# A change to a kernel

A Trainium2 kernel in Tile for eight cores. Each change is traced through the code before it is run; then its result is given, and at the end why.

## The inputs

From the reference program:

~~~python
D_MODEL = 1024
BATCH = 1
SEQ = 256
DEPTH = 2
DEC_BATCH = 1
DEC_SEQ = 1024
PAST_LEN = 512
GRID_W = 64
D_MIX = 2 * D_MODEL
A_INNER = D_MIX // 2
A_HEAD_DIM = 64
A_HEADS = A_INNER // A_HEAD_DIM
A_GROUPS = 4
A_HPG = A_HEADS // A_GROUPS
A_D_STATE = 128
A_GN = A_GROUPS * A_D_STATE
A_CONV = 4
A_CONV_CH = A_INNER + 2 * A_GN
A_CHUNK = 128
A_IN = A_INNER + A_CONV_CH + 2 * A_HEADS
B_CH = D_MIX // 2
B_CONV = 31
B_IN = 3 * B_CH
L0_IN = A_IN + B_IN
L0_OUT = A_INNER + B_CH
C_WIDTH = D_MIX
C_GROUPS = 16
C_GROUP_DIM = C_WIDTH // C_GROUPS
C_CHUNK = 128
L1_IN = 3 * C_WIDTH
ALPHA = (2 * DEPTH) ** 0.25
BETA = (8 * DEPTH) ** -0.25
LN_EPS = 1e-5
RMS_EPS = 1e-5
POS_BASE = 10000.0
kernel_name = "hybrid_ssd_conformer_gmlp_diffusion_step"
_first_inputs = setup_float32
_narrow_inputs = setup_float32
~~~

The reference program's inputs, by name, type and shape, before any split over the cores:

~~~text
x_prompt: bfloat16 [1, 256, 1024]
x_sample: bfloat16 [1, 1024, 1024]
state_ssd_fwd_l0: bfloat16 [1, 16, 64, 128]
state_ssd_bwd_l0: bfloat16 [1, 16, 64, 128]
c: bfloat16 [1, 1024]
c_ctx: bfloat16 [1024]
ada_w_l0: bfloat16 [1024, 3072]
ada_b_l0: bfloat16 [3072]
w_in_l0: bfloat16 [1024, 6176]
a_conv_w_l0: bfloat16 [4, 2048]
a_conv_b_l0: bfloat16 [2048]
a_dt_bias_f_l0: bfloat16 [16]
a_dt_bias_b_l0: bfloat16 [16]
a_log_f_l0: bfloat16 [16]
a_log_b_l0: bfloat16 [16]
a_d_l0: bfloat16 [16]
a_norm_w_l0: bfloat16 [1024]
b_conv_w_l0: bfloat16 [31, 1024]
b_conv_b_l0: bfloat16 [1024]
b_ln_g_l0: bfloat16 [1024]
b_ln_b_l0: bfloat16 [1024]
w_out_l0: bfloat16 [2048, 1024]
ln_g_l0: bfloat16 [1024]
ln_b_l0: bfloat16 [1024]
ada_w_l1: bfloat16 [1024, 3072]
ada_b_l1: bfloat16 [3072]
w_in_l1: bfloat16 [1024, 6144]
c_ln_g_l1: bfloat16 [2048]
c_ln_b_l1: bfloat16 [2048]
c_ws_l1: bfloat16 [16, 128, 128]
c_bs_l1: bfloat16 [16, 128]
w_out_l1: bfloat16 [2048, 1024]
ln_g_l1: bfloat16 [1024]
ln_b_l1: bfloat16 [1024]
~~~

## The kernel

This version passes the check below. Parts that the changes do not touch are left out, as marked.

~~~python
import numpy as np
# ... lines 2 to 7 stand in the diff
OP = mybir.AluOpType
RG = [list(range(8))]
ALPHA = 4.0 ** 0.25
EPS = 1e-5
CORES = ("core_a", "core_b", "hbm")
def input_shard_spec():
    return {
        "ada_w_l0": (None, CORES),
        "ada_w_l1": (None, CORES),
        "ada_b_l0": (CORES,),
        "ada_b_l1": (CORES,),
        "state_ssd_fwd_l0": (None, CORES, None, None),
        "state_ssd_bwd_l0": (None, CORES, None, None),
        "a_dt_bias_f_l0": (CORES,),
# ... lines 22 to 28 left out
def _bf(a):
    import jax.numpy as jnp
    return np.asarray(jnp.asarray(a, dtype=jnp.float32).astype(jnp.bfloat16))
def _consts():
# ... lines 33 to 35 left out
    le = (i[:, None] <= i[None, :])
    ge = (i[:, None] >= i[None, :])
    eye = (i[:, None] == i[None, :])
    masks = np.concatenate([gt, lt, le, ge, eye], axis=1).astype(np.float32)
# ... lines 40 to 50 left out
def kernel(tc, ins, outs):
    nc = tc.nc
    ins = {k: v[:] for k, v in ins.items()}
    outs = [o[:] for o in outs]
    pid = nc.partition_id()
# ... lines 56 to 58 left out
    def after(inst, *prev, sync=True):
        cls = mybir.DependencyClass.Sync if sync else mybir.DependencyClass.NoSync
        for p in prev:
            if p is not None:
                tc.add_manual_dep(inst.ins, p.ins.name, mybir.DependencyInfo(cls, mybir.DependencyReason.DATA), reason="order")
    def W(name, cols, w):
        return ins[name].rearrange("(k p) n -> p k n", p=128)[:, :, cols:cols + w]
    from contextlib import ExitStack
    es = ExitStack()
    with es:
        cp = es.enter_context(tc.sbuf_pool(name="const", bufs=1))
        pp = es.enter_context(tc.psum_pool(name="ps", bufs=1))
        sp = es.enter_context(tc.sbuf_pool(name="small", bufs=2))
        t1 = es.enter_context(tc.sbuf_pool(name="tok", bufs=1))
        wop = es.enter_context(tc.sbuf_pool(name="wo", bufs=1, side="right"))
        def ps(tag="mm", shape=(128, 512), dt=F32, bufs=3):
            return pp.tile(list(shape), dt, name=tag, tag=tag, bufs=bufs)
# ... lines 76 to 82 left out
        adab = [cp.tile([1, 384], BF, name=f"adab{l}") for l in range(2)]
        crow = cp.tile([16, 128], BF, name="crow")
        masks = cp.tile([128, 5, 128], BF, name="masks")
        M_GT, M_LT, M_LE, M_GE, EYE = (masks[:, m, :] for m in range(5))
        pos = ap.tile([80, 2048], BF, name="pos")
        w0 = xp.tile([128, 8, 900], BF, name="w0")
        wsrc = ins["w_in_l0"].rearrange("(k p) n -> p k n", p=128)
        bcol = pid // 2
        offs = [3104 + pid * 128, 4128 + pid * 128, 5152 + pid * 128, 1024 + pid * 128,
                2048 + bcol * 128, 2560 + bcol * 128, pid * 128]
        def load_w0(m, eng):
            eng.dma_start(out=w0[:, :, 128 * m:128 * m + 128], in_=wsrc[:, :, bass.ds(offs[m], 128)])
        xpr = ins["x_prompt"].rearrange("o (c p) n -> p (o c) n", p=128)
        xsa = ins["x_sample"].rearrange("o (c p) n -> p (o c) n", p=128)
        xtg = [ap.tile([128, n, 1024], BF, name=f"xtok{i}") for i, n in enumerate((2, 4, 4))]
        q_ = nc.sync
        q_.dma_start(out=adaw[0][:], in_=ins["ada_w_l0"].rearrange("(k p) n -> p k n", p=128))
        nc.scalar.dma_start(out=crow[0:8, :], in_=ins["c_ctx"].rearrange("(k p) -> k p", p=128))
        nc.scalar.dma_start(out=crow[8:16, :], in_=ins["c"].rearrange("o (k p) -> (o k) p", p=128))
        nc.scalar.dma_start(out=masks[:], in_=masks_d[:, :].rearrange("p (m f) -> p m f", m=5))
        nc.scalar.dma_start(out=adab[0][:], in_=ins["ada_b_l0"].rearrange("(o n) -> o n", o=1))
        q_.dma_start(out=xtg[0][:], in_=xpr)
        load_w0(3, q_)
        ones = cp.tile([128, 128], BF, name="ones")
        nc.vector.memset(ones[:], 1.0)
        vr = cp.tile([128, 128], BF, name="vr")
        nc.vector.memset(vr[:], 0.0)
        wbr = cp.tile([32, 128], BF, name="wbr")
        nc.vector.memset(wbr[:], 0.0)
        hrow = cp.tile([1, 10], BF, name="hrow")
        brow = cp.tile([1, 256], BF, name="brow")
        st_in = l0.tile([128, 2, 128], BF, name="st_in")
        cofs = [pid * 128, 1024 + bcol * 128, 1536 + bcol * 128]
        small = []
        for j, nm in enumerate(("a_dt_bias_f_l0", "a_dt_bias_b_l0", "a_log_f_l0", "a_log_b_l0", "a_d_l0")):
            small.append((hrow[:, 2 * j:2 * j + 2], ins[nm].rearrange("(o n) -> o n", o=1)))
        for j in range(3):
            small.append((vr[32 + 4 * j:36 + 4 * j, :], ins["a_conv_w_l0"][:, bass.ds(cofs[j], 128)]))
            small.append((vr[44 + j:45 + j, :], ins["a_conv_b_l0"][bass.ds(cofs[j], 128)].rearrange("(o n) -> o n", o=1)))
        for j in range(2):
            small.append((brow[:, 128 * j:128 * j + 128], ins["a_conv_b_l0"][bass.ds(cofs[j], 128)].rearrange("(o n) -> o n", o=1)))
        small.append((vr[47:48, :], ins["b_conv_b_l0"].rearrange("(o n) -> o n", o=1)))
        for j, nm in enumerate(("b_ln_g_l0", "b_ln_b_l0", "a_norm_w_l0", "ln_g_l0", "ln_b_l0", "ln_g_l1", "ln_b_l1")):
            small.append((vr[48 + 8 * j:56 + 8 * j, :], ins[nm].rearrange("(k p) -> k p", p=128)))
        small.append((vr[104:120, :], ins["c_ln_g_l1"].rearrange("(k p) -> k p", p=128)))
        for k4 in range(8):
            nj = 4 if k4 < 7 else 3
            small.append((wbr[4 * k4:4 * k4 + 4, 0:32 * nj].rearrange("q (j c) -> q j c", c=32),
                          ins["b_conv_w_l0"][4 * k4:4 * k4 + nj, :].rearrange("j (q c) -> q j c", c=32)))
# ... lines 132 to 160 left out
        o1024 = cp.tile([128, 128], BF, name="o1024")
# ... lines 162 to 164 left out
        zrow = cp.tile([1, 512], BF, name="zrow")
# ... lines 166 to 172 left out
        def adaln(l):
            pa = ps("pcs", (128, 6), bufs=2)
# ... lines 175 to 181 left out
            with tc.collective(replica_groups=RG, stream="s0", shared_outs=[al[:]], sems=1) as cc:
                inc = cc.remote_dma_broadcast_einops(al[:], mine[:], remote_sem=cc.sems[0], repeat="R p f -> S p R f")
                cc.wait_inc(cc.sems[0], inc, acquire=[al[:]])
# ... lines 185 to 191 left out
        def evac(out, in_):
            nev[0] += 1
            if nev[0] % 2:
                return nc.vector.tensor_copy(out, in_)
            return nc.scalar.activation(out, in_, ACT.Copy)
        sh0, sc0, ga0 = ada0
        TB = ((0, 256), (256, 512), (768, 512))
        def xT(gi):
# ... lines 200 to 210 left out
            for k in range(8):
                p = ps()
                nc.tensor.matmul(p[:], pos[:, 128 * k:128 * k + 128], pos[:, 1024 + t0 - 256:1024 + t0 + 256], start=True, stop=True, skip_group_check=True)
                for q in range(n // 128):
                    nc.tensor.matmul(p[:, 128 * q:128 * q + 128], xtg[gi][:, q, 128 * k:128 * k + 128], EYE,
                                     start=False, stop=True, skip_group_check=True)
                if k % 2:
                    nc.vector.tensor_scalar(hT[:, k, t0:t0 + n], p[:], sc0[:, k, 1:2], sh0[:, k, 1:2], OP.mult, OP.add)
                else:
                    nc.scalar.activation(hT[:, k, t0:t0 + n], p[:], ACT.Identity, scale=sc0[:, k, 1:2], bias=sh0[:, k, 1:2])
        xT(0)
        pv = ps("pcs", (128, 160), BF, bufs=2)
        nc.tensor.transpose(pv[:, 0:128], vr[:], EYE)
        nc.tensor.transpose(pv[:, 128:160], wbr[:], EYE[0:32, 0:32])
        vc = cp.tile([128, 160], F32, name="vc")
        nc.vector.tensor_copy(vc[:], pv[:])
        ph = ps("pcs", (128, 10), bufs=2)
        nc.tensor.matmul(ph[:], ones[0:1, :], hrow[:], start=True, stop=True)
        hb = cp.tile([128, 10], F32, name="hb")
        nc.vector.tensor_copy(hb[:], ph[:])
        dga = xp.tile([128, 12, 128], BF, name="dga")
        for k in range(12):
            nc.gpsimd.tensor_scalar(dga[:, k, :], EYE, vc[:, 32 + k:33 + k], None, OP.mult)
        dI = l0.tile([128, 2, 128], BF, name="dI")
        for h in range(2):
            nc.gpsimd.tensor_scalar(dI[:, h, :], EYE, hb[:, 8 + h:9 + h], None, OP.mult)
        q32 = cp.tile([128, 32], BF, name="q32")
        with nc.allow_low_precision("0/1"):
            nc.vector.tensor_reduce(q32[:], EYE.rearrange("p (b t) -> p t b", b=4), mybir.AxisListType.X, OP.add)
        dgb = xp.tile([128, 8, 4, 32], BF, name="dgb")
        wbh = cp.tile([128, 32], BF, name="wbh")
        nc.vector.tensor_scalar(wbh[:], vc[:, 128:160], 0.5, None, OP.mult)
        nc.gpsimd.tensor_tensor(dgb[:].rearrange("p k q c -> p (k q) c"), wbh[:].unsqueeze(2).broadcast_to([128, 32, 32]),
                                q32[:].unsqueeze(1).broadcast_to([128, 32, 32]), OP.mult)
        x0a = t1.tile([128, 8, 160], BF, name="xa", tag="xa", bufs=1)
        def own_tokens():
            for k0 in (0, 4):
                p = ps(shape=(128, 4, 128))
                for k in range(4):
                    cs = slice(128 * (k0 + k), 128 * (k0 + k) + 128)
                    nc.tensor.matmul(p[:, k, :], xo_s[:, cs], EYE, start=True, stop=False)
                    nc.tensor.matmul(p[:, k, :], pos[:, cs], sel_o[:], start=False, stop=True)
                nc.scalar.activation(x0a[:, k0:k0 + 4, 32:160], p[:], ACT.Copy, scale=ALPHA)
            p = ps(shape=(128, 8, 32))
            for k in range(8):
                nc.tensor.matmul(p[:, k, :], xo_p[:, 128 * k:128 * k + 128], EYE[0:32, 0:32], start=True, stop=True)
            nc.scalar.activation(x0a[:, :, 0:32], p[:], ACT.Copy, scale=ALPHA)
        def proj(m, t0, n):
            p = ps()
# ... lines 260 to 272 left out
        pdt = ps("pcs", (128, 10, 4), bufs=2)
# ... lines 274 to 281 left out
        def in_proj(t0, n):
            for j in range(3):
                p = proj(3 + j, t0, n)
                evac(raw[j][:, RO(t0):RO(t0) + n], p[:, 0:n])
            for c in range(t0 // 128, (t0 + n) // 128):
                for k in range(8):
                    nc.tensor.matmul(pdt[:, c, :], hT[:, k, 128 * c:128 * c + 128], w0[:, k, 896:900], start=(k == 0), stop=False)
                nc.tensor.matmul(pdt[:, c, :], ones[0:1, :], hrow[:, 0:4], start=False, stop=True)
        def conv4(t0, n):
            for j in (1, 2):
                p = ps()
# ... lines 293 to 295 left out
                last_silu.append(nc.scalar.activation(bcT[j - 1][:, t0:t0 + n], p[:, 0:n], ACT.Silu, bias=vc[:, 44 + j:45 + j]))
            for cp2 in range(t0 // 256, (t0 + n) // 256):
                p = ps(shape=(128, 2, 256))
                for q in range(2):
                    c = 2 * cp2 + q
                    o = RO(128 * c)
                    for j in range(2):
                        for k in range(4):
                            nc.tensor.matmul(p[:, q, 128 * j:128 * j + 128], raw[j][:, o + k - 2:o + k + 126], dga[:, 4 * j + k, :], start=(k == 0), stop=False)
                        nc.tensor.matmul(p[:, q, 128 * j:128 * j + 128], ones[0:1, :], brow[:, 128 * j:128 * j + 128], start=False, stop=True)
                last_silu.append(nc.scalar.activation(xsB[:, 2 * cp2:2 * cp2 + 2, :], p[:], ACT.Silu))
# ... lines 307 to 315 left out
        after(spl, *last_silu, sync=False)
        aneg = l0.tile([128, 4], F32, name="aneg")
        ae = nc.scalar.activation(aneg[:], hb[:, 4:8], ACT.Exp)
        after(ae, spl, sync=False)
        dta = l0.tile([128, 10, 4], F32, name="dta")
        nc.vector.scalar_tensor_tensor(dta[:], dt[:], -1.0, aneg[:].unsqueeze(1).broadcast_to([128, 10, 4]), OP.mult, OP.mult)
        own_tokens()
        ada1 = adaln(1)
        ada = [ada0, ada1]
        esa.close()
        wo0 = wop.tile([128, 16, 1024], BF, name="wo", tag="wo", bufs=1)
        so0 = ins["w_out_l0"].rearrange("(k p) n -> p k n", p=128)
        so1 = ins["w_out_l1"].rearrange("(k p) n -> p k n", p=128)
        s1 = ins["w_in_l1"].rearrange("(k p) n -> p k n", p=128)
        for q in range(4):
            nc.sync.dma_start(out=wo0[:, 4 * q:4 * q + 4, :], in_=so0[:, 4 * q:4 * q + 4, :])
        for k in range(8):
# ... lines 333 to 338 stand in the diff
        nc.gpsimd.memset(upad[:, 0:16], 0.0)
        nc.gpsimd.memset(upad[:, 272:288], 0.0)
        nc.gpsimd.memset(upad[:, 1312:1332], 0.0)
        gsrc = l0.tile([128, 8, 160], BF, name="gsrc")
        usrc = l0.tile([128, 8, 160], BF, name="usrc")
        uall = l0.tile([128, 8, 160], BF, name="uall")
        gall = l0.tile([128, 8, 160], BF, name="gall")
        sz = l0.tile([128, 1280], BF, name="sz")
        def tanh_of(p, n):
            th = sp.tile([128, 512], BF, name="th")
            after(nc.scalar.activation(th[:, 0:n], p[:, 0:n], ACT.Tanh, scale=0.5), spl, sync=False)
            return th
        def zp(i):
# ... lines 352 to 354 left out
            nc.vector.scalar_tensor_tensor(sz[:, t0:t0 + n], th[:, 0:n], 1.0, p[:, 0:n], OP.add, OP.mult)
        def glu(i):
# ... lines 357 to 359 left out
            nc.vector.scalar_tensor_tensor(upad[:, UO(t0):UO(t0) + n], th[:, 0:n], 1.0, p[:, 0:n], OP.add, OP.mult)
# ... lines 361 to 364 left out
        def conv31(i):
            t0, n = TB[i]
            p = ps()
# ... lines 368 to 371 left out
            nc.scalar.activation(a2a_view(usrc, t0, n), tokv(p[:, 0:n], t0, n), ACT.Identity, bias=vc[:, 47:48])
        def gatep(i):
# ... lines 374 to 376 left out
            nc.vector.scalar_tensor_tensor(a2a_view(gsrc, t0, n), tokv(th[:, 0:n], t0, n), 1.0, tokv(p[:, 0:n], t0, n), OP.add, OP.mult)
        def a2a_u():
            with tc.collective(replica_groups=RG, stream="u", shared_outs=[uall[:], gall[:]], sems=2) as cc:
                for k, (d, s) in enumerate(((uall, usrc), (gall, gsrc))):
                    inc = cc.remote_dma_broadcast_einops(d[:], s[:], remote_sem=cc.sems[k], rearrange="R p S f -> S p R f")
                    cc.wait_inc(cc.sems[k], inc, acquire=[d[:]])
# ... lines 383 to 385 left out
        pst = ps("pcs", (128, 2, 128), BF, bufs=2)
        for d in range(2):
            nc.tensor.transpose(pst[:, d, :], st_in[:, d, :], EYE)
        H, Hb = [None, None], [None, None]
        seen = set()
        def unit(d, c):
            e_col = 127 if d == 0 else 0
            cs = slice(128 * c, 128 * c + 128)
            first, last = {0: (0, 1), 1: (1, 0)}[d], {0: (1, 9), 1: (0, 2)}[d]
            if c == (0, 1)[d]:
                H[d] = Hb[d] = None
            if c == (2, 9)[d]:
                H[d] = S_.tile([128, 128], F32, name="H", tag=f"H{d}")
                nc.vector.tensor_copy(H[d][:], pst[:, d, :])
                Hb[d] = S_.tile([128, 128], BF, name="Hb", tag=f"Hb{d}")
                nc.vector.tensor_copy(Hb[d][:], pst[:, d, :])
            rh = S_.tile([128, 2, 128], BF, name="rh", tag="rh")
            nc.gpsimd.tensor_tensor(rh[:], masks[:, 2 + d, :].unsqueeze(1).broadcast_to([128, 2, 128]),
                                    dta[:, c, 2 * d:2 * d + 2].unsqueeze(2).broadcast_to([128, 2, 128]), OP.mult)
            p = ps("le", (128, 2, 2, 128), bufs=2)
            nc.tensor.matmul(p[:, 0], M_GT if d == 0 else M_LT, rh[:], start=True, stop=True)
            nc.tensor.matmul(p[:, 1], ones[:], rh[:], start=True, stop=True)
            LE = S_.tile([128, 2, 2, 128], BF, name="LE", tag="LE")
            nc.scalar.activation(LE[:], p[:], ACT.Exp)
            pcs = ps("pcs", (128, 2, 128), bufs=2)
            nc.tensor.matmul(pcs[:, 0, :], BT[:, cs], CT[:, cs], start=True, stop=True)
            cbm = S_.tile([128, 128], BF, name="cbm", tag="cbm")
            nc.vector.tensor_tensor(cbm[:], pcs[:, 0, :], masks[:, 2 + d, :], OP.mult)
            M = S_.tile([128, 2, 128], BF, name="M", tag="M")
            nc.vector.tensor_tensor(M[:], LE[:, 0], cbm[:].unsqueeze(1).broadcast_to([128, 2, 128]), OP.mult)
            ce = S_.tile([128, 2, 128], BF, name="ce", tag="ce")
            nc.vector.tensor_tensor(ce[:], LE[:, 1], CT[:, cs].unsqueeze(1).broadcast_to([128, 2, 128]), OP.mult)
            xs_c = xsB[:, c, 0:128].rearrange("p (h f) -> p h f", h=2)
            xd = S_.tile([128, 2, 64], BF, name="xd", tag="xd")
            nc.gpsimd.tensor_tensor(xd[:], xs_c, dt[:, c, 2 * d:2 * d + 2].unsqueeze(2).broadcast_to([128, 2, 64]), OP.mult)
            need_state = not (c == last[1])
            if need_state:
                xdd = S_.tile([128, 2, 64], BF, name="xdd", tag="xdd")
                nc.vector.tensor_tensor(xdd[:], xd[:], LE[:, 0, :, e_col].unsqueeze(2).broadcast_to([128, 2, 64]), OP.mult)
                nc.tensor.matmul(pcs[:, 1, :], xsB[:, c, 128:256], xdd[:].rearrange("p h f -> p (h f)"), start=True, stop=True)
            py = ps("py", (128, 128), bufs=1)
            second = c in seen
            seen.add(c)
            if second:
                nc.tensor.matmul(py[:], EYE, ypart[:, c, :], start=True, stop=True, skip_group_check=True)
            for h in range(2):
                o = py[64 * h:64 * h + 64, :]
                mm = [(xd[:, h, :], M[:, h, :])]
                if d == 0:
                    mm.append((xsB[:, c, 64 * h:64 * h + 64], dI[:, h, :]))
                if Hb[d] is not None:
                    mm.append((Hb[d][:, 64 * h:64 * h + 64], ce[:, h, :]))
                for n_, (a, b) in enumerate(mm):
                    nc.tensor.matmul(o, a, b, start=(n_ == 0 and not second), stop=(n_ == len(mm) - 1), skip_group_check=second)
            if second:
                nc.vector.tensor_tensor(a2a_view(ysrc, 128 * c, 128), tokv(py[:], 128 * c, 128), tokv(sz[:, cs], 128 * c, 128), OP.mult)
            else:
                nc.scalar.activation(ypart[:, c, :], py[:], ACT.Copy)
            if need_state:
                Hn = S_.tile([128, 128], F32, name="H", tag=f"H{d}")
                if H[d] is None:
                    nc.vector.tensor_copy(Hn[:], pcs[:, 1, :])
                else:
                    for h in range(2):
                        hs = slice(64 * h, 64 * h + 64)
                        nc.vector.scalar_tensor_tensor(Hn[:, hs], H[d][:, hs], LE[:, 1, h, e_col:e_col + 1], pcs[:, 1, hs], OP.mult, OP.add)
                if c == last[0]:
                    nc.gpsimd.tensor_copy(hfin[:, d, :], Hn[:])
                else:
                    Hb[d] = S_.tile([128, 128], BF, name="Hb", tag=f"Hb{d}")
                    nc.vector.tensor_copy(Hb[d][:], Hn[:])
                H[d] = Hn
        zp(0)
        for (d, c) in ((0, 0), (1, 1)):
            unit(d, c)
        glu(0)
        glu(1)
        for (d, c) in ((0, 1), (1, 0)):
            unit(d, c)
        glu(2)
        shifts()
        pf = ps("pcs", (128, 2, 128), BF, bufs=2)
        for d in range(2):
# ... lines 469 to 475 stand in the diff
            for fn, i in filler[2 * s_:2 * s_ + 2]:
# ... lines 477 to 482 stand in the diff
            inc = cc.remote_dma_broadcast_einops(yall[:], ysrc[:], remote_sem=cc.sems[0], rearrange="R p S f -> S p R f")
# ... lines 484 to 510 stand in the diff
            nc.vector.tensor_scalar(y[:].bitcast(I32), v.bitcast(I32), -0.5, float(0x5f3759df), OP.mult, OP.add)
            for it in range(3):
                nc.vector.tensor_tensor(a[:], v, y[:], OP.mult)
                nc.vector.scalar_tensor_tensor(a[:], a[:], -0.5, y[:], OP.mult, OP.mult)
                if it < 2:
                    y2 = pool.tile(shp, F32, name="nwy", tag="nwy", bufs=2)
                    nc.vector.scalar_tensor_tensor(y2[:], a[:], 1.5, y[:], OP.add, OP.mult)
# ... lines 518 to 546 stand in the diff
        nc.vector.tensor_scalar(hq[:], vc[:, 48:64], 0.25, None, OP.mult)
        uth = t0p.tile([128, 8, 160], BF, name="uth")
        for b in range(8):
            nc.scalar.activation(uth[:, b, :], ub[:, b, :], ACT.Tanh, scale=hg[:, b:b + 1], bias=hg[:, 8 + b:9 + b])
            nc.vector.tensor_scalar(ub[:, b, :], ub[:, b, :], hq[:, b:b + 1], hq[:, 8 + b:9 + b], OP.mult, OP.add)
# ... lines 552 to 558 stand in the diff
            p = ps("le", (128, 2, 160), bufs=2)
            for q in range(2):
# ... lines 561 to 598 stand in the diff
        sh1, sc1, ga1 = ada[1]
        lng, lnb = vc[:, 72:80], vc[:, 80:88]
        mg = t1.tile([128, 8, 2], F32, name="mg")
        mb = t1.tile([128, 8, 2], F32, name="mb")
        nc.gpsimd.tensor_tensor(mg[:], sc1[:], lng.unsqueeze(2).broadcast_to([128, 8, 2]), OP.mult)
        nc.gpsimd.tensor_tensor(mb[:], sc1[:], lnb.unsqueeze(2).broadcast_to([128, 8, 2]), OP.mult)
# ... lines 605 to 642 stand in the diff
                nc.tensor.matmul(pvp[32 * b:32 * b + 32, :], h1[:, k, 0:32], w1[1][:, k, 512 * b:512 * b + 512], start=(k == 0), stop=(k == 7),
                                 tile_position=(0, 32 * b))
        bst = l1.tile([128, 6], F32, name="bst")
        nc.vector.bn_stats(bst[:], pvp[:])
        mvp = l1.tile([128, 2], F32, name="mvp")
        nc.vector.bn_aggr(mvp[:], bst[:])
        mm2 = l1.tile([128, 2], F32, name="mm2")
        nc.vector.tensor_copy(mm2[:, 0:1], mvp[:, 0:1])
        nc.vector.scalar_tensor_tensor(mm2[:, 1:2], mvp[:, 0:1], mvp[:, 0:1], mvp[:, 1:2], OP.mult, OP.add)
        qs = l1.tile([128, 4, 32], F32, name="qs")
        nc.vector.tensor_scalar(qs[:], q32[:].unsqueeze(1).broadcast_to([128, 4, 32]), 0.25, None, OP.mult)
        pq = ps("pcs", (128, 2), bufs=2)
        nc.tensor.matmul(pq[:], qs[:].rearrange("p b t -> p (b t)"), mm2[:], start=True, stop=True)
        mq = l1.tile([128, 2], F32, name="mq")
        nc.vector.tensor_copy(mq[:], pq[:])
        vq = l1.tile([128, 2], F32, name="vq")
        nc.vector.tensor_tensor(vq[:, 0:1], mq[:, 0:1], mq[:, 0:1], OP.mult)
        nc.vector.tensor_tensor(vq[:, 0:1], mq[:, 1:2], vq[:, 0:1], OP.subtract)
        nc.vector.tensor_scalar(vq[:, 0:1], vq[:, 0:1], 0.0, EPS, OP.max, OP.add)
        rsqrt(vq[:, 1:2], vq[:, 0:1], l1, True)
        vhp = l1.tile([128, 512], BF, name="vhp")
        nc.vector.tensor_scalar(vhp[:], pvp[:], mq[:, 0:1], vq[:, 1:2], OP.subtract, OP.mult)
        vdram = nc.dram_tensor("vprompt", [8 * 128 * 512], BF)
        vd = vdram[:]
        vmine = nc.dram_tensor("vmine", [128 * 512], BF)
        nc.sync.dma_start(out=vmine[:].rearrange("(p f) -> p f", p=128), in_=vhp[:])
# ... lines 669 to 684 stand in the diff
            pvs.append(p)
        mvs = l1.tile([128, 2], F32, name="mvs")
        nc.vector.bn_aggr(mvs[:], bs4[:].rearrange("p b s -> p (b s)"))
        rs_ = l1.tile([128, 2], F32, name="rs_")
        nc.vector.tensor_scalar(rs_[:, 1:2], mvs[:, 1:2], EPS, None, OP.add)
        rsqrt(rs_[:, 0:1], rs_[:, 1:2], l1, True)
        nc.vector.scalar_tensor_tensor(rs_[:, 1:2], mvs[:, 0:1], -1.0, rs_[:, 0:1], OP.mult, OP.mult)
        for b in range(4):
            if b % 2:
                nc.vector.tensor_scalar(vh[:, 512 * b:512 * b + 512], pvs[b][:], mvs[:, 0:1], rs_[:, 0:1], OP.subtract, OP.mult)
            else:
                nc.scalar.activation(vh[:, 512 * b:512 * b + 512], pvs[b][:], ACT.Identity, scale=rs_[:, 0:1], bias=rs_[:, 1:2])
        ug = l1.tile([128, 16, 160], BF, name="ug")
        trip = [(0, 3), (3, 3), (6, 3), (9, 3), (12, 3), (15, 1)]
        for (b0, nb) in trip:
            pg = ps("mm", (128, 3, 160))
            for b in range(nb):
                for k in range(8):
                    nc.tensor.matmul(pg[:, b, :], w1[2][:, k, 128 * (b0 + b):128 * (b0 + b) + 128], h1[:, k, :], start=(k == 0), stop=(k == 7))
            sg = sp.tile([128, 3, 160], BF, name="sg")
            nc.scalar.activation(sg[:, 0:nb, :], pg[:, 0:nb, :], ACT.Silu)
            pu = ps("mm", (128, 3, 160))
            for b in range(nb):
                for k in range(8):
                    nc.tensor.matmul(pu[:, b, :], w1[0][:, k, 128 * (b0 + b):128 * (b0 + b) + 128], h1[:, k, :], start=(k == 0), stop=(k == 7))
            nc.vector.tensor_tensor(ug[:, b0:b0 + nb, :], pu[:, 0:nb, :], sg[:, 0:nb, :], OP.mult)
        ss = l1.tile([128, 16, 160], BF, name="ss")
        for (b0, nb) in trip:
            p = ps("le", (128, 3, 160), bufs=2)
            for b in range(nb):
                gi = b0 + b
                nc.tensor.matmul(p[:, b, 32:160], vh[:, 128 * gi:128 * gi + 128], wT[:, gi, :], start=True, stop=True)
# ... lines 717 to 740 stand in the diff
~~~

## The check

Each version is built for the chip and then run in the instruction-level simulator with its race detector on. The run must end, and the outputs must be finite and agree with the reference within bounds. A version can fail by a data race, a semaphore race, a deadlock, NaN or inf, wrong values, a read of memory that it has not written, or a refusal by the build. The simulator fills memory that was never written with NaN and refuses most reads of bytes that still belong to an earlier tile. Tile gives a tile its slot at its first write; tiles of one tag take their slots in the order in which the code first writes them, while other ready work may be reordered; a deadlock over slots is found when the kernel is built.

## Change 1, to the kernel above

~~~diff
--- before.py
+++ after.py
@@ -2,6 +2,8 @@
 from concourse import mybir
 import concourse.bass as bass
 import concourse.tile as tile
+from concourse.libnrt import PhysicalAddress, logical_to_physical_core_id
+from concourse.replica_groups import get_dma_mask_from_physical
 BF = mybir.dt.bfloat16
 F32 = mybir.dt.float32
 ACT = mybir.ActivationFunctionType
@@ -333,6 +335,31 @@
             nc.vector.tensor_scalar(wo0[:, k, :], wo0[:, k, :], vc[:, 64 + k:65 + k], None, OP.mult)
         esS = ExitStack()
         S_ = esS.enter_context(tc.sbuf_pool(name="ssd", bufs=3, reuse_waits="tile"))
+        ws = S_.tile([128, 16, 128], BF, name="ws", bufs=1)
+        nc.sync.dma_start(out=ws[:], in_=ins["c_ws_l1"].rearrange("g i j -> i g j"))
+        bB = S_.tile([128, 2048], BF, name="bB", bufs=1)
+        nc.sync.dma_start(out=bB[:], in_=ins["c_ln_b_l1"].rearrange("(o n) -> o n", o=1).broadcast_to([128, 2048]))
+        bs = S_.tile([16, 128], BF, name="bs", bufs=1)
+        nc.sync.dma_start(out=bs[:], in_=ins["c_bs_l1"])
+        wT = cp.tile([128, 16, 128], BF, name="wT")
+        sb_ = cp.tile([128, 16, 160], BF, name="sbias")
+        wTp = cp.tile([128, 16, 32], BF, name="wTp")
+        poff = (pid % 4) * 32
+        def spatial_weights():
+            for q in range(2):
+                p = ps("le", (128, 8, 128), BF, bufs=2)
+                for b in range(8):
+                    nc.tensor.transpose(p[:, b, :], ws[:, 8 * q + b, :], EYE)
+                evac(wT[:, 8 * q:8 * q + 8, :], p[:])
+            nc.gpsimd.tensor_copy(wTp[:], wT[:, :, bass.ds(poff, 32)])
+            for q in range(4):
+                p = ps("pcs", (128, 4, 128), bufs=2)
+                for b in range(4):
+                    gi = 4 * q + b
+                    nc.tensor.matmul(p[:, b, :], bB[:, 128 * gi:128 * gi + 128], wT[:, gi, :], start=True, stop=False)
+                    nc.tensor.matmul(p[:, b, :], EYE[0:16, gi:gi + 1].broadcast_to([16, 128]), bs[:], start=False, stop=True)
+                evac(sb_[:, 4 * q:4 * q + 4, 32:160], p[:])
+            nc.gpsimd.tensor_copy(sb_[:, :, 0:32], sb_[:, :, bass.ds(poff + 32, 32)])
         upad = xp.tile([128, 1332], BF, name="upad")
         U4 = xp.tile([128, 4, 1328], BF, name="U4")
         UO = lambda t0: 16 + t0 if t0 < 256 else 288 + t0 - 256
@@ -469,7 +496,7 @@
             nc.tensor.transpose(pf[:, d, :], hfin[:, d, :], EYE)
         hmine = l0.tile([128, 2, 128], BF, name="hmine")
         nc.scalar.activation(hmine[:], pf[:], ACT.Copy)
-        filler = [(zp, 1), (zp, 2), (gatep, 0), (gatep, 1), (gatep, 2), (conv31, 0), (conv31, 1), (conv31, 2)]
+        filler = [(gatep, 0), (gatep, 1), (gatep, 2), (zp, 1), (zp, 2), (conv31, 0), (conv31, 1), (conv31, 2)]
         for s_ in range(8):
             unit(0, 2 + s_)
             unit(1, 9 - s_)
@@ -477,6 +504,7 @@
                 fn(i)
             if s_ == 3:
                 a2a_u()
+        spatial_weights()
         yall = l0.tile([128, 8, 160], BF, name="yall")
         hall = l0.tile([128, 8, 256], BF, name="hall")
         with tc.collective(replica_groups=RG, stream="s2", shared_outs=[yall[:], hall[:]], sems=2) as cc:
@@ -484,27 +512,22 @@
             cc.wait_inc(cc.sems[0], inc, acquire=[yall[:]])
             inc = cc.remote_dma_broadcast_einops(hall[:], hmine[:].rearrange("p d n -> p (d n)"), remote_sem=cc.sems[1], repeat="R p f -> S p R f")
             cc.wait_inc(cc.sems[1], inc, acquire=[hall[:]])
-        for d in range(2):
-            nc.sync.dma_start(out=outs[2 + d].rearrange("o h p n -> (o h p) n").rearrange("(r q) n -> q r n", q=128),
-                              in_=hall[:, :, 128 * d:128 * d + 128])
         esS.close()
         esx.close()
         t0p = es0.enter_context(tc.sbuf_pool(name="t0", bufs=1, reuse_waits="tile"))
         w1p = es.enter_context(tc.sbuf_pool(name="w1v", bufs=1, side="right", reuse_waits="tile"))
         w1 = [None] * 3
-        def load_w1(b, pool):
+        def load_w1(b, pool, behind=None):
             w1[b] = pool.tile([128, 8, 2048], BF, name=f"w1_{b}", tag=f"w1_{b}", bufs=1)
             for k in range(0, 8, 2):
-                nc.sync.dma_start(out=w1[b][:, k:k + 2, :], in_=s1[:, k:k + 2, 2048 * b:2048 * b + 2048])
+                after(nc.sync.dma_start(out=w1[b][:, k:k + 2, :], in_=s1[:, k:k + 2, 2048 * b:2048 * b + 2048]), behind)
         load_w1(1, w1p)
-        def rsqrt(out, v, pool, newton):
+        def rsqrt(out, v, pool, newton=False):
             shp = list(v.shape)
             if not newton:
                 t = pool.tile(shp, F32, name="rq", tag="rq", bufs=1)
-                i = nc.scalar.activation(t[:], v, ACT.Sqrt)
-                with nc.allow_low_precision("bf16 factor"):
-                    nc.vector.reciprocal(out, t[:])
-                return i
+                nc.scalar.activation(t[:], v, ACT.Ln)
+                return nc.scalar.activation(out, t[:], ACT.Exp, scale=-0.5)
             y = pool.tile(shp, F32, name="nwy", tag="nwy", bufs=2)
             a = pool.tile(shp, F32, name="nwa", tag="nwa", bufs=1)
             I32 = mybir.dt.int32
@@ -518,29 +541,29 @@
                     y = y2
                 else:
                     nc.vector.scalar_tensor_tensor(out, a[:], 1.5, y[:], OP.add, OP.mult)
-        def stats(src, sq, pool, newton=False):
-            p = ps("le", (128, 2, 160), bufs=2)
-            for b in range(8):
-                nc.tensor.matmul(p[:, 0, :], o1024[:], src[:, b, :], start=(b == 0), stop=(b == 7))
-            for b in range(8):
-                nc.tensor.matmul(p[:, 1, :], o1024[:], sq[:, b, :], start=(b == 0), stop=(b == 7))
-            mean = pool.tile([128, 160], F32, name="mean", tag="mean", bufs=1)
-            nc.vector.tensor_copy(mean[:], p[:, 0, :])
-            m2 = pool.tile([128, 160], F32, name="m2", tag="m2", bufs=1)
-            nc.vector.tensor_tensor(m2[:], mean[:], mean[:], OP.mult)
+        def rstd_mr(p, n, pool, newton=False):
+            m2 = pool.tile([128, n], F32, name="m2", tag="m2", bufs=1)
+            nc.scalar.activation(m2[:], p[:, 0, :], ACT.Square)
             nc.vector.tensor_tensor(m2[:], p[:, 1, :], m2[:], OP.subtract)
-            rstd = pool.tile([128, 160], BF, name="rstd", tag="rstd", bufs=1)
+            rstd = pool.tile([128, n], BF, name="rstd", tag="rstd", bufs=1)
             nc.vector.tensor_scalar(m2[:], m2[:], 0.0, EPS, OP.max, OP.add)
             rsqrt(rstd[:], m2[:], pool, newton)
-            return mean, rstd
-        def bc8(t):
-            return t[:].unsqueeze(1).broadcast_to([128, 8, 160])
+            mr = pool.tile([128, n], BF, name="mr", tag="mr", bufs=1)
+            nc.vector.tensor_tensor(mr[:], p[:, 0, :], rstd[:], OP.mult)
+            return rstd, mr
+        def bc(t, nb):
+            return t[:].unsqueeze(1).broadcast_to([128, nb, t.shape[-1]])
         usq = t0p.tile([128, 8, 160], BF, name="sq", tag="sq")
         nc.gpsimd.tensor_tensor(usq[:], uall[:], uall[:], OP.mult)
-        mean, rstd = stats(uall, usq, t0p, newton=True)
+        pst = ps("le", (128, 2, 160), bufs=2)
+        for b in range(8):
+            nc.tensor.matmul(pst[:, 0, :], o1024[:], uall[:, b, :], start=(b == 0), stop=(b == 7))
+        for b in range(8):
+            nc.tensor.matmul(pst[:, 1, :], o1024[:], usq[:, b, :], start=(b == 0), stop=(b == 7))
+        rstd, mr = rstd_mr(pst, 160, t0p, newton=True)
         ub = t0p.tile([128, 8, 160], BF, name="ub")
-        nc.vector.tensor_tensor(ub[:], uall[:], bc8(mean), OP.subtract)
-        nc.vector.tensor_tensor(ub[:], ub[:], bc8(rstd), OP.mult)
+        nc.vector.tensor_tensor(ub[:], uall[:], bc(rstd, 8), OP.mult)
+        nc.vector.tensor_tensor(ub[:], ub[:], bc(mr, 8), OP.subtract)
         hg = t0p.tile([128, 16], F32, name="hg")
         nc.vector.tensor_scalar(hg[:], vc[:, 48:64], 0.5, None, OP.mult)
         hq = t0p.tile([128, 16], F32, name="hq")
@@ -552,7 +575,8 @@
         nc.vector.tensor_tensor(ub[:], ub[:], gall[:], OP.mult)
         nc.vector.scalar_tensor_tensor(ub[:], uth[:], 1.0, ub[:], OP.add, OP.mult)
         ysq = t0p.tile([128, 8, 160], BF, name="sq", tag="sq")
-        nc.vector.tensor_tensor(ysq[:], yall[:], yall[:], OP.mult)
+        yfirst = nc.vector.tensor_tensor(ysq[:, 0:4, :], yall[:, 0:4, :], yall[:, 0:4, :], OP.mult)
+        nc.scalar.activation(ysq[:, 4:8, :], yall[:, 4:8, :], ACT.Square)
         yr = t0p.tile([128, 4, 160], BF, name="yr")
         yv = t0p.tile([128, 4, 160], F32, name="yv")
         for gg in range(2):
@@ -561,38 +585,50 @@
                 for b in range(2):
                     nc.tensor.matmul(p[:, q, :], o256[:], ysq[:, 4 * gg + 2 * q + b, :], start=(b == 0), stop=(b == 1))
             nc.vector.tensor_scalar(yv[:, 2 * gg:2 * gg + 2, :], p[:], 4 * EPS, None, OP.add)
-        rsqrt(yr[:], yv[:], t0p, False)
+        rsqrt(yr[:], yv[:], t0p)
         yn = t0p.tile([128, 8, 160], BF, name="yn")
         nc.vector.tensor_tensor(yn[:].rearrange("p (g b) t -> p g b t", g=4), yall[:].rearrange("p (g b) t -> p g b t", g=4),
                                 yr[:].unsqueeze(2).broadcast_to([128, 4, 2, 160]), OP.mult)
-        def out_ln(wo, kin, x_res, gate, pool):
-            groups = ((0, 3), (3, 3), (6, 2))
+        def out_ln(wo, kin, x_res, gate, pool, c0, n, groups, tags, newton=False):
             accs = []
             for gi, (b0, nb) in enumerate(groups):
-                p = pp.tile([128, 3, 160], F32, name="acc", tag="mm", bufs=3)
-                nc.tensor.matmul(p[:, 0:nb, :], zrow[:, 0:128], zrow[:, 0:160 * nb], start=True, stop=True, skip_group_check=True)
+                p = pp.tile([128, nb, n], F32, name="acc", tag=tags[gi][0], bufs=tags[gi][1])
+                nc.tensor.matmul(p[:], zrow[:, 0:128], zrow[:, 0:n * nb], start=True, stop=True, skip_group_check=True)
                 accs.append((p, b0, nb))
-            for ki, (kt, kk, wk) in enumerate(kin):
-                for (p, b0, nb) in accs:
+            r = pool.tile([128, 8, n], BF, name="r", tag="r", bufs=2)
+            sq = pool.tile([128, 8, n], BF, name="sq", tag="sq", bufs=1)
+            pst = ps("le", (128, 2, n), bufs=2)
+            nc.tensor.matmul(pst[:], zrow[:, 0:128], zrow[:, 0:2 * n], start=True, stop=True, skip_group_check=True)
+            h = len(kin) // 2
+            for (p, b0, nb), ks in [(a, kin[0:h]) for a in accs] + [(a, kin[h:]) for a in accs]:
+                last = ks[-1] is kin[-1]
+                for i, (kt, kk, wk) in enumerate(ks):
                     for b in range(nb):
-                        nc.tensor.matmul(p[:, b, :], wo[:, wk, 128 * (b0 + b):128 * (b0 + b) + 128], kt[:, kk, :],
-                                         start=False, stop=(ki == len(kin) - 1), skip_group_check=True)
-            r = pool.tile([128, 8, 160], BF, name="r", tag="r", bufs=1)
-            for (p, b0, nb) in accs:
+                        nc.tensor.matmul(p[:, b, :], wo[:, wk, 128 * (b0 + b):128 * (b0 + b) + 128], kt[:, kk, c0:c0 + n],
+                                         start=False, stop=(last and i == len(ks) - 1), skip_group_check=True)
+                if not last:
+                    continue
                 for b in range(nb):
                     for (a, z, cnd) in ((0, 32, 0), (32, 160, 1)):
-                        nc.vector.scalar_tensor_tensor(r[:, b0 + b, a:z], p[:, b, a:z], gate[:, b0 + b, cnd:cnd + 1], x_res[:, b0 + b, a:z], OP.mult, OP.add)
-            sq = pool.tile([128, 8, 160], BF, name="sq", tag="sq", bufs=1)
-            nc.vector.tensor_tensor(sq[:], r[:], r[:], OP.mult)
-            mean, rstd = stats(r, sq, pool)
-            nc.vector.tensor_tensor(r[:], r[:], bc8(mean), OP.subtract)
-            nc.vector.tensor_tensor(r[:], r[:], bc8(rstd), OP.mult)
-            return r
-        xh = out_ln(wo0, [(ub, k, 8 + k) for k in range(8)] + [(yn, k, k) for k in range(8)], x0a, ga0, t1)
+                        a, z = max(a, c0), min(z, c0 + n)
+                        if a < z:
+                            nc.vector.scalar_tensor_tensor(r[:, b0 + b, a - c0:z - c0], p[:, b, a - c0:z - c0], gate[:, b0 + b, cnd:cnd + 1],
+                                                           x_res[:, b0 + b, a:z], OP.mult, OP.add)
+                nc.scalar.activation(sq[:, b0:b0 + nb, :], r[:, b0:b0 + nb, :], ACT.Square)
+                for b in range(b0, b0 + nb):
+                    nc.tensor.matmul(pst[:, 0, :], o1024[:], r[:, b, :], start=False, stop=(b == 7), skip_group_check=True)
+                for b in range(b0, b0 + nb):
+                    nc.tensor.matmul(pst[:, 1, :], o1024[:], sq[:, b, :], start=False, stop=(b == 7), skip_group_check=True)
+            return (r, *rstd_mr(pst, n, pool, newton))
+        G3 = ((0, 3), (3, 3), (6, 2))
+        xh, rstd, mr = out_ln(wo0, [(ub, k, 8 + k) for k in range(8)] + [(yn, k, k) for k in range(8)], x0a, ga0, t1, 0, 160, G3, [("mm", 3)] * 3)
         es0.close()
         w1q = es.enter_context(tc.sbuf_pool(name="w1q", bufs=1, side="right", reuse_waits="tile"))
-        load_w1(2, w1q)
-        load_w1(0, w1q)
+        load_w1(2, w1q, yfirst)
+        load_w1(0, w1q, yfirst)
+        for d in range(2):
+            nc.scalar.dma_start(out=outs[2 + d].rearrange("o h p n -> (o h p) n").rearrange("(r q) n -> q r n", q=128),
+                                in_=hall[:, :, 128 * d:128 * d + 128])
         wo1 = wop.tile([128, 16, 1024], BF, name="wo", tag="wo", bufs=1)
         for q in range(4):
             nc.sync.dma_start(out=wo1[:, 4 * q:4 * q + 4, :], in_=so1[:, 4 * q:4 * q + 4, :])
@@ -605,38 +641,18 @@
         nc.gpsimd.tensor_tensor(mb[:], mb[:], sh1, OP.add)
         h1 = t1.tile([128, 8, 160], BF, name="h1")
         x1a = t1.tile([128, 8, 160], BF, name="xa", tag="xa", bufs=1)
-        for k in range(8):
-            for (a, z, cnd) in ((0, 32, 0), (32, 160, 1)):
-                nc.vector.tensor_scalar(h1[:, k, a:z], xh[:, k, a:z], mg[:, k, cnd:cnd + 1], mb[:, k, cnd:cnd + 1], OP.mult, OP.add)
+        for k0 in range(0, 8, 2):
+            ks = slice(k0, k0 + 2)
+            nc.vector.tensor_tensor(xh[:, ks, :], xh[:, ks, :], bc(rstd, 2), OP.mult)
+            nc.vector.tensor_tensor(xh[:, ks, :], xh[:, ks, :], bc(mr, 2), OP.subtract)
+            for k in (k0, k0 + 1):
+                for (a, z, cnd) in ((0, 32, 0), (32, 160, 1)):
+                    nc.vector.tensor_scalar(h1[:, k, a:z], xh[:, k, a:z], mg[:, k, cnd:cnd + 1], mb[:, k, cnd:cnd + 1], OP.mult, OP.add)
         lnga = t1.tile([128, 16], F32, name="lnga")
         nc.gpsimd.tensor_scalar(lnga[:], vc[:, 72:88], ALPHA, None, OP.mult)
         for k in range(8):
             nc.gpsimd.tensor_scalar(x1a[:, k, :], xh[:, k, :], lnga[:, k:k + 1], lnga[:, 8 + k:9 + k], OP.mult, OP.add)
         l1 = es.enter_context(tc.sbuf_pool(name="l1", bufs=1, reuse_waits="tile"))
-        ws = l1.tile([128, 16, 128], BF, name="ws", tag="a")
-        nc.scalar.dma_start(out=ws[:], in_=ins["c_ws_l1"].rearrange("g i j -> i g j"))
-        bB = l1.tile([128, 2048], BF, name="bB", tag="b")
-        nc.scalar.dma_start(out=bB[:], in_=ins["c_ln_b_l1"].rearrange("(o n) -> o n", o=1).broadcast_to([128, 2048]))
-        bs = l1.tile([1, 2048], BF, name="bs")
-        nc.scalar.dma_start(out=bs[:], in_=ins["c_bs_l1"].rearrange("g i -> (g i)").rearrange("(o n) -> o n", o=1))
-        wT = l1.tile([128, 16, 128], BF, name="wT")
-        for q in range(2):
-            p = ps("le", (128, 8, 128), BF, bufs=2)
-            for b in range(8):
-                nc.tensor.transpose(p[:, b, :], ws[:, 8 * q + b, :], EYE)
-            evac(wT[:, 8 * q:8 * q + 8, :], p[:])
-        sb_ = l1.tile([128, 16, 160], BF, name="sbias")
-        wTp = l1.tile([128, 16, 32], BF, name="wTp")
-        poff = (pid % 4) * 32
-        nc.gpsimd.tensor_copy(wTp[:], wT[:, :, bass.ds(poff, 32)])
-        for q in range(4):
-            p = ps("pcs", (128, 4, 128), bufs=2)
-            for b in range(4):
-                gi = 4 * q + b
-                nc.tensor.matmul(p[:, b, :], bB[:, 128 * gi:128 * gi + 128], wT[:, gi, :], start=True, stop=False)
-                nc.tensor.matmul(p[:, b, :], ones[0:1, :], bs[:, 128 * gi:128 * gi + 128], start=False, stop=True)
-            evac(sb_[:, 4 * q:4 * q + 4, 32:160], p[:])
-        nc.gpsimd.tensor_copy(sb_[:, :, 0:32], sb_[:, :, bass.ds(poff + 32, 32)])
         pvp = ps("py", (128, 512), bufs=1)
         for k in range(8):
             for b in range(4):
@@ -669,16 +685,16 @@
         with tc.collective(replica_groups=RG, stream="s3", shared_outs=[vd], sems=1) as cc:
             inc = cc.remote_dma_broadcast_einops(vd, vmine[:], remote_sem=cc.sems[0], repeat="R c -> S (R c)")
             cc.wait_inc(cc.sems[0], inc, acquire=[vd])
-        vp = l1.tile([128, 4, 512], BF, name="vp", tag="b")
+        vp = l1.tile([128, 4, 512], BF, name="vp")
         vview = vd.rearrange("(c r b t f) -> c r t b f", c=2, r=4, b=4, t=32)
         cidx = pid // 4
         for q in range(4):
             nc.sync.dma_start(out=vp[32 * q:32 * q + 32, :, :], in_=vview[bass.ds(cidx, 1), q].squeeze(0) if False else vview[bass.ds(cidx, 1), q].rearrange("c t b f -> (c t) b f"))
-        vh = l1.tile([128, 2048], BF, name="vh", tag="a")
+        vh = l1.tile([128, 2048], BF, name="vh")
         pvs = []
         bs4 = l1.tile([128, 4, 6], F32, name="bs4")
         for b in range(4):
-            p = ps() if b < 3 else ps("pcs", bufs=2)
+            p = ps("le" if b < 2 else "pcs", bufs=2)
             for k in range(8):
                 nc.tensor.matmul(p[:], h1[:, k, 32:160], w1[1][:, k, 512 * b:512 * b + 512], start=(k == 0), stop=(k == 7))
             nc.vector.bn_stats(bs4[:, b, :], p[:])
@@ -717,24 +733,37 @@
                 nc.tensor.matmul(p[:, b, 0:32], vp[:, gi // 4, 128 * (gi % 4):128 * (gi % 4) + 128], wTp[:, gi, :], start=True, stop=True)
                 nc.vector.scalar_tensor_tensor(ss[:, gi, :], p[:, b, :], vc[:, 104 + gi:105 + gi], sb_[:, gi, :], OP.mult, OP.add)
             nc.vector.tensor_tensor(ug[:, b0:b0 + nb, :], ug[:, b0:b0 + nb, :], ss[:, b0:b0 + nb, :], OP.mult)
-        xf = out_ln(wo1, [(ug, k, k) for k in range(16)], x1a, ga1, t1)
-        xo = l1.tile([128, 8, 160], BF, name="xo")
-        for k in range(8):
-            nc.vector.tensor_scalar(xo[:, k, :], xf[:, k, :], vc[:, 88 + k:89 + k], vc[:, 96 + k:97 + k], OP.mult, OP.add)
-        pts = ps("le", (128, 8, 128), BF, bufs=2)
-        ptp = ps("le", (128, 8, 128), BF, bufs=2)
-        for k in range(8):
-            nc.tensor.transpose(pts[:, k, :], xo[:, k, 32:160], EYE)
-            nc.tensor.transpose(ptp[0:32, k, :], xo[:, k, 0:32], EYE)
-        fs = l1.tile([128, 1024], BF, name="fs")
-        fp = l1.tile([32, 1024], BF, name="fp")
-        nc.vector.tensor_copy(fs[:], pts[:].rearrange("p k f -> p (k f)"))
-        nc.scalar.activation(fp[:], ptp[0:32].rearrange("p k f -> p (k f)"), ACT.Copy)
-        fsa = w1p.tile([128, 8, 1024], BF, name="fsa", tag="w1_1", bufs=1)
+        fsa = w1p.tile([64, 8, 1024], BF, name="fsa", tag="w1_1", bufs=1)
         fpa = w1q.tile([32, 8, 1024], BF, name="fpa", tag="w1_2", bufs=1)
-        with tc.collective(replica_groups=RG, stream="s0", shared_outs=[fsa[:], fpa[:]], sems=2) as cc:
-            for k, (d, s) in enumerate(((fpa, fp), (fsa, fs))):
-                inc = cc.remote_dma_broadcast_einops(d[:], s[:], remote_sem=cc.sems[k], repeat="R p f -> S p R f")
-                cc.wait_inc(cc.sems[k], inc, acquire=[d[:]])
-        nc.sync.dma_start(out=outs[0].rearrange("o (r p) f -> p (o r) f", r=8), in_=fpa[:])
-        nc.scalar.dma_start(out=outs[1].rearrange("o (r p) f -> p (o r) f", r=8), in_=fsa[:])
+        def finish(c0, n, dsts, tags, stream):
+            xf, rstd, mr = out_ln(wo1, [(ug, k, k) for k in range(16)], x1a, ga1, t1, c0, n, ((0, 4), (4, 4)), tags)
+            nc.vector.tensor_tensor(xf[:], xf[:], bc(rstd, 8), OP.mult)
+            nc.vector.tensor_tensor(xf[:], xf[:], bc(mr, 8), OP.subtract)
+            for k in range(8):
+                nc.vector.tensor_scalar(xf[:, k, :], xf[:, k, :], vc[:, 88 + k:89 + k], vc[:, 96 + k:97 + k], OP.mult, OP.add)
+            srcs = []
+            for i, (d, a, z, w) in enumerate(dsts):
+                pt = ps("py" if i else "le", (128, 8, 128), BF, bufs=1 if i else 2)
+                for k in range(8):
+                    nc.tensor.transpose(pt[0:z - a, k, :], xf[:, k, a - c0:z - c0], EYE)
+                f = l1.tile([z - a, 1024], BF, name=f"f{a}")
+                if i:
+                    nc.scalar.activation(f[:], pt[0:z - a].rearrange("p k f -> p (k f)"), ACT.Copy)
+                else:
+                    nc.vector.tensor_copy(f[:], pt[0:z - a].rearrange("p k f -> p (k f)"))
+                srcs.append(f)
+            with tc.collective(replica_groups=RG, stream=stream, shared_outs=[d[:] for (d, *_) in dsts], sems=len(dsts)) as cc:
+                for arm in tc.SwitchCoreId([mybir.EngineType.Pool], n=128):
+                    rank = arm.logical % 8
+                    tgt = PhysicalAddress.from_phys(logical_to_physical_core_id(arm.logical - rank, arm.node_id_4, trn_type="TRN2"), node_id=arm.node_id_4)
+                    mask = get_dma_mask_from_physical(arm.pa.phys, tgt.phys)
+                    for k, ((d, a, z, w), f) in enumerate(zip(dsts, srcs)):
+                        cc.remote_dma(d[:, rank, :], f[:], remote_sem=cc.sems[k], pid=tgt.pnc, routing_id=tgt.rid, dma_engine_mask=mask)
+                for k, (d, a, z, w) in enumerate(dsts):
+                    cc.wait_inc(cc.sems[k], 8 * bin(mask).count("1"), acquire=[d[:]])
+            for k, (d, a, z, w) in enumerate(dsts):
+                nc.sync.dma_start(out=w, in_=d[:])
+        o1 = outs[1].rearrange("o (r p) f -> p (o r) f", r=8)
+        fsb = w1q.tile([64, 8, 1024], BF, name="fsb", tag="w1_0", bufs=1)
+        finish(0, 96, [(fpa, 0, 32, outs[0].rearrange("o (r p) f -> p (o r) f", r=8)), (fsa, 32, 96, o1[0:64])], [("mm", 3)] * 2, "f0")
+        finish(96, 64, [(fsb, 96, 160, o1[64:128])], [("mm", 3), ("pcs", 2)], "f1")
~~~

### Trace

1. The diff in order.
 - Imports: `PhysicalAddress`, `logical_to_physical_core_id`, `get_dma_mask_from_physical`.
 - `ws`, `bB`, `bs` move to pool `ssd`; `wT`, `sbias`, `wTp` to `const`; `spatial_weights()` uses tags `le` and `pcs`; `bs` becomes [16,128].
 - `filler` is reordered, and `spatial_weights()` follows the unit loop.
 - The `hall` stores move behind `es0.close()`, onto the scalar queue; `load_w1` gains `behind`.
 - `rsqrt` uses Ln and Exp; `stats` becomes `rstd_mr`.
 - `ysq` is split over two engines.
 - `out_ln` takes a column window, groups and PSUM tags, with sums in a `le` tile.
 - `h1` normalises in pairs.
 - `vp` and `vh` lose shared tags; `pvs` uses `le` and `pcs`.
 - The tail becomes two `finish` calls with `remote_dma` and `SwitchCoreId`, streams f0 and f1, and tiles `fsa`, `fpa`, `fsb`.

2. Do the moved spatial weights have writers? `ws`, `bB` and `bs` are each filled by a sync DMA before use. The bias matmul has stationary `EYE[0:16, gi:gi+1].broadcast_to([16, 128])` and moving `bs[:]` [16,128]. For gi=0, 7 and 15 it selects row gi on all 128 output rows, the value the old ones-row product gave. The `le` tile is 8·128·2 = 2048 bytes, one bank; the `pcs` tile is 4·128·4 = 2048. The GpSimd copies touch SBUF only. `wTp` and `sb_[:, :, 0:32]` are written before the `ss` loop reads them. Closed.

3. Does reordering `filler` leave `sz` unwritten? Trip 0 runs gatep 0 and 1; trip 1 gatep 2 and zp 1; trip 2 zp 2 and conv31 0; trip 3 conv31 1 and 2, then `a2a_u()`. The first chunk of this loop met twice is c=6: `unit(1, 9 - s_)` at s_=3, then `unit(0, 2 + s_)` at s_=4. `sz` columns 256 to 1279 are written by trip 2, so every second visit finds its data. `usrc` and `gsrc` are complete at s_=3.

4. Does the name `pst` break the state seeds? `unit` reads the outer `pst` for c=2 and c=9, inside the loop. The rebinding to a `le` tile comes after the last `unit` call, and `out_ln` has its own local. Nothing is read through the wrong name.

5. Is the new statistics path legal and finite? `rstd_mr` squares `p[:, 0, :]` on ScalarE from PSUM, then VectorE subtracts with one PSUM and one SBUF input, within the one-PSUM-input rule of the Trainium skill's PSUM page. `OP.max, OP.add` with 0.0 and EPS keeps Ln's argument positive, and exp(-0.5·ln v) is the inverse root. x·rstd − mean·rstd is the old result.

6. Does `out_ln` accumulate correctly? Each acc bank is first covered by a zero product with start=True; later matmuls use start=False and add. Layer 0: 3·160·4 = 1920 bytes. `finish`: 4·96·4 = 1536 and 4·64·4 = 1024. The `le` sum tile is 2·160·4 = 1280 at most. `zrow` is 512 wide and the largest slice is 480. No second start=True falls in an open bank, so the first_mm clearing described on the PSUM page does no harm. Windows: c0=0, n=96 gives 0:32 and 32:96; c0=96, n=64 drops the first pair and gives 96:160, local 0:64. All 160 columns are covered once.

7. Can the slots lock up? `r` has two slots: layer 0, first `finish`, second `finish`; the third waits for readers of the first, which precede it in the code. `pvs` holds two `le` and two `pcs` tiles while the first trip loop uses `mm`; `le` is wanted again only after the `vh` writes. `fsb` takes tag `w1_0` after `w1_0`'s matmuls. The `behind` edge points to an earlier VectorE instruction. No cycle appears.

8. Is `hall` still live at its late store? It comes from pool `l0`, and the store is written after `es0.close()` and the w1q loads. Whether `l0` belongs to `es0` stands in a left-out line, so this stays open.

9. The tail: who receives? `rank = arm.logical % 8`, and the target is `arm.logical - rank`. For arms 0, 3 and 7 the target is logical core 0 each time. Each core sends `f[:]` into `d[:, rank, :]` on that one core, incrementing `cc.sems[k]` there. The previous broadcast had R and S both as cores, so each core received eight slices.

10. Who waits? The line `cc.wait_inc(cc.sems[k], 8 * bin(mask).count("1"), acquire=[d[:]])` stands after the arm loop, not under a core test. One program serves all eight cores, so every core executes it. With m bits in every sender's mask, core 0 may collect 8·m from its eight senders. On cores 1 to 7 no printed line aims an increment at their `cc.sems[k]`: their own send goes to core 0 and so do the other seven. Their value stays at 0 against 8·m.

11. Could something else fill it? The shared source is `f`, and its local completion is not this remote semaphore. No second target or rebroadcast follows; the next lines are `nc.sync.dma_start(out=w, in_=d[:])`, ordered behind the wait. Were the wait passed on cores 1 to 7, `fpa` would hold no gathered slices there. Whether the simulator models every receiving core, or only the gathering one, is not printed. The Trainium skill's hang page names an unsatisfiable semaphore wait as a usual cause of a hang. `mask` is also the last arm's value; its bit count per arm is not printed.

12. Ranking. The gather to one core with a wait on all is the strongest fault: on seven cores nothing printed can satisfy it on any schedule. The late read of `hall` hangs on a left-out line and is only possible. Everything earlier closes. The forecast is a hang in the first `finish`, with reserve because the runtime treatment of the non-receiving cores is not shown.

Verdict before the run: it deadlocks (chance of passing: 36 in 100).

### Result

The version deadlocked.

~~~text
concourse.bass_interp.DeadlockException: Deadlock detected!
 Core 3 deadlocked waiting for Sem108 (collective_7_88), sem=0 is_ge 128 in instruction I-7094
 Core 3 deadlocked waiting for Sem97 (barrier_Pool_Activation_PE_DVE_SP_release), sem=0 is_ge 1 in instruction I-6310
 Core 4 deadlocked wait
~~~

## Trying a fix

Steps 9 to 11 found this: core 3's Sem108 (collective_7_88) stays at 0 against 128, which is 8 times 16 mask bits, because only core 0 is targeted. Every core announces and stores `d`, so all need the slices. The message is cut at core 4.

~~~diff
--- before.py
+++ after.py
@@ -754,12 +754,7 @@
                 srcs.append(f)
             with tc.collective(replica_groups=RG, stream=stream, shared_outs=[d[:] for (d, *_) in dsts], sems=len(dsts)) as cc:
-                for arm in tc.SwitchCoreId([mybir.EngineType.Pool], n=128):
-                    rank = arm.logical % 8
-                    tgt = PhysicalAddress.from_phys(logical_to_physical_core_id(arm.logical - rank, arm.node_id_4, trn_type="TRN2"), node_id=arm.node_id_4)
-                    mask = get_dma_mask_from_physical(arm.pa.phys, tgt.phys)
-                    for k, ((d, a, z, w), f) in enumerate(zip(dsts, srcs)):
-                        cc.remote_dma(d[:, rank, :], f[:], remote_sem=cc.sems[k], pid=tgt.pnc, routing_id=tgt.rid, dma_engine_mask=mask)
-                for k, (d, a, z, w) in enumerate(dsts):
-                    cc.wait_inc(cc.sems[k], 8 * bin(mask).count("1"), acquire=[d[:]])
+                for k, ((d, a, z, w), f) in enumerate(zip(dsts, srcs)):
+                    inc = cc.remote_dma_broadcast_einops(d[:], f[:], remote_sem=cc.sems[k], repeat="R p f -> S p R f")
+                    cc.wait_inc(cc.sems[k], inc, acquire=[d[:]])
             for k, (d, a, z, w) in enumerate(dsts):
                 nc.sync.dma_start(out=w, in_=d[:])
~~~

Each core now receives eight pushes per destination, and `inc` is the count those pushes deliver, so every store reads gathered slices. The two-part finish, its tiles and streams f0 and f1 stay. Tile sizes do not change. The remaining risk is a fault hidden by the deadlock, such as a value error in the second window; it does not show in the printed lines. Chance of passing: 83 in 100.

The patched version passed the check.

The run confirms that the patched broadcast ends the deadlock with right values; the patched version was not run on a chip. It cures the fault, since all eight cores receive what they announce, but it gives up the gather to one core. "so all need the slices" goes further than the printed lines: each core does store `d`, but whether the check reads the outputs of cores 1 to 7 is not printed. The two windows and streams stay.

## Why change 1 failed

A core may announce only a count that some sender raises on that same core. As called here, `cc.wait_inc` executes nothing and holds no engine; this core's later accesses of `d`, and the end of the kernel, wait for the count. This comes from how the tools treat an announced count and from the code. Before the change the broadcast pushed to every core and returned the matching `inc`. The program was built; on a chip this would be one of the unsatisfiable semaphore waits that the Trainium skill's hang page gives as a usual cause of a hang, but it was not run there.

The trace in hindsight. The forecast was right; steps 9 and 10 decided it. A statement is wrong in its wording: step 10 says of the `cc.wait_inc` line that every core executes it; the line executes nothing, and what every core has is the announced count. The conclusion of that step stands. The result settles step 11's doubt: cores other than the gathering one are modelled. Step 8 rested on left-out lines about `l0`; the patched version keeps that late store and passes. Step 7's slot reading fits a built program.

To carry over. When a broadcast becomes a gather to one core, check for each core which sender raises the semaphore whose count it announces, that cores receiving nothing announce nothing, and that any tile such a core still stores has been written there.
